# A change to a kernel

A Trainium2 kernel in raw Bass. Each change is traced through the code before it is run; then its result is given, and at the end why.

## The inputs

From the reference program:

~~~python
D_MODEL = 1024
BATCH = 1
SEQ = 256
DEPTH = 1
DEC_BATCH = 8
DEC_SEQ = 8
PAST_LEN = 2048
PAGE_SIZE = 128
D_CONF = D_MODEL
CONF_KERNEL = 31
D_SSM = D_MODEL
SSM_HEAD_DIM = 64
SSM_HEADS = D_SSM // SSM_HEAD_DIM
SSM_GROUPS = 2
SSM_HPG = SSM_HEADS // SSM_GROUPS
SSM_STATE = 128
SSM_CONV = 4
SSD_CHUNK = 128
XBC_DIM = D_SSM + 2 * SSM_GROUPS * SSM_STATE
D_MIX = D_CONF + D_SSM
IN_COLS = 2 * D_CONF + D_SSM + XBC_DIM + SSM_HEADS
MOE_GROUPS = 4
EXPERTS_PER_GROUP = 8
N_EXPERTS = MOE_GROUPS * EXPERTS_PER_GROUP
TOP_K_INNER = 2
D_EXPERT = D_MODEL // 2
EPS = 1e-6
kernel_name = 'hymba_conformer_ssd_hmoe_step'
~~~

The reference program's inputs, by name, type and shape:

~~~text
x_prompt: float32 [1, 256, 1024]
x_sample: float32 [8, 8, 1024]
state_conf_conv: float32 [1, 8, 30, 1024]
state_ssm_conv: float32 [1, 8, 3, 1536]
state_ssm: float32 [1, 8, 16, 64, 128]
ln_mix: float32 [1, 1024]
w_in: float32 [1, 1024, 4624]
conf_dw_w: float32 [1, 31, 1024]
conf_dw_b: float32 [1, 1024]
conf_ln_g: float32 [1, 1024]
conf_ln_b: float32 [1, 1024]
ssm_conv_w: float32 [1, 4, 1536]
ssm_conv_b: float32 [1, 1536]
ssm_dt_bias: float32 [1, 16]
ssm_a_log: float32 [1, 16]
ssm_d: float32 [1, 16]
ssm_norm_g: float32 [1, 1024]
w_out: float32 [1, 2048, 1024]
ln_ffn: float32 [1, 1024]
router_group_w: float32 [1, 1024, 4]
router_group_b: float32 [1, 4]
router_expert_w: float32 [1, 4, 1024, 8]
router_expert_b: float32 [1, 4, 8]
expert_w_gate: float32 [1, 32, 1024, 512]
expert_w_up: float32 [1, 32, 1024, 512]
expert_w_down: float32 [1, 32, 512, 1024]
ln_final: float32 [1024]
~~~

## The kernel

This version passes the check below. Parts that the changes do not touch are left out, as marked.

~~~python
from contextlib import ExitStack
import concourse.bass as bass
from concourse import mybir
ALU = mybir.AluOpType
ACT = mybir.ActivationFunctionType
AX = mybir.AxisListType
F32 = mybir.dt.float32
I32 = mybir.dt.int32
P = 128
D = 1024
KD = D // P
TP = 256
NB, TB = 8, 8
TS = NB * TB
T = TP + TS
TILES = [(0, 128), (128, 128), (256, 64)]
NC = D // P
# ... lines 18 to 20 left out
SH = SW - 1
H, HD, NS, G = 16, 64, 128, 2
XBC = D + 2 * G * NS
XC_N = XBC // P
C_UA, C_UB, C_Z, C_X, C_DT = 0, D, 2 * D, 3 * D, 3 * D + XBC
SEQ_W = HIST + TB
U_W = HIST + TP + NB * SEQ_W
XSEQ_W = SH + TB
X_W = SH + TP + NB * XSEQ_W
EPS = 1e-6
NE, EG, NG = 32, 8, 4
FE = 512
CAP = 64
# ... lines 34 to 36 left out
R = 6
UNIT = 4096
UNITS = ["ub0", "ua0", "ub1", "ua1", "x0", "x1", "x2", "z0", "z1", "o0", "o1", "o2", "o3"]
N_MIX = len(UNITS)
LATE = NE - 8
# ... lines 42 to 46 left out
EXPERT = expert_units()
E_AT = {unit: j for j, unit in enumerate(EXPERT)}
# ... lines 49 to 54 left out
        for c0 in (4 * half, 4 * half + 2):
# ... lines 56 to 112 left out
    for n, (name, _) in enumerate(JOBS):
# ... lines 114 to 131 left out
def moe_jobs():
    tokens = lambda i: [("tokens", (i, h), "xgt", 2 * i + h + 1) for h in range(2)]
    down = lambda i: [("down", 2 * i + j, "yo", 2 * i + j + 1) for j in range(2)]
# ... lines 135 to 146 left out
def build(nc, A, O):
    hn_dram = nc.dram_tensor("hn_scratch", (T, D), F32).ap()
    with ExitStack() as ctx:
# ... lines 150 to 152 left out
        def S(name):
            if name not in sems:
                sems[name] = ctx.enter_context(nc.semaphore("s_" + name))
            return sems[name]
        bank = [ctx.enter_context(nc.psum_tensor(f"bank{i}", [P, 512], F32)) for i in range(8)]
        ring = sb("ring", [P, R, UNIT])
        xv = sb("x_v_y", [P, 3 * D + 2 * NC * T])
        xtf, vy = xv[:, 0:3 * D], xv[:, 3 * D:]
        xt = xtf.rearrange("p (r d) -> p r d", r=3)
        ra = sb("region_a", [P, NC * U_W + KD * T])
        rb = sb("region_b", [P, XC_N * X_W])
        zz = sb("zz", [P, NC, T])
        xcx = sb("xcx", [P, XC_N * (T + SH + TS)])
# ... lines 166 to 170 left out
        zf, vf, xcf, yf = flat(zz), vy[:, 0:NC * T], xcx[:, 0:XC_N * T], vy[:, NC * T:]
        ident = sb("ident", [P, P])
        masks = sb("masks", [P, 5 * P])
        tri, later, before, ones = (masks[:, P * i:P * i + P] for i in range(4))
# ... lines 175 to 185 left out
        ssq = sb("ssq", [P, 8])
        rst = sb("rst", [P, 8])
# ... lines 188 to 192 left out
        u = ra[:, 0:NC * U_W].rearrange("p (c t) -> p c t", c=NC)
        u_seq = u[:, :, HIST + TP:].rearrange("p c (b w) -> p c b w", b=NB)
        ht = ra[:, NC * U_W:].rearrange("p (k t) -> p k t", k=KD)
        xb = rb[:, :].rearrange("p (c t) -> p c t", c=XC_N)
# ... lines 197 to 204 left out
        wdt = xtf[:, 2304:2304 + KD * H].rearrange("p (k h) -> p k h", k=KD)
        us_rows = xcf[0:HIST + TS, 0:D]
        dtr = yf[:, 0:T]
        xdt = [ring[:, 0, 2 * D:3 * D], rb[:, D:2 * D]]
        xdt2 = rb[:, 2 * D:2 * D + 512]
        bm = rb[:, 2560:3072].rearrange("p (b n) -> p b n", b=NB // 2)
        bt = [xtf[:, 2816:3072], rb[:, 3072:3328]]
        bt2 = rb[:, 3584:3712]
        cbm2 = rb[:, 3712:3776]
        cbm = [xsf[:, G * P * r:G * P * r + G * P].rearrange("p (g i) -> p g i", g=G) for r in range(2)]
        seg = [ra[:, H * P * r:H * P * r + H * P].rearrange("p (h i) -> p h i", h=H) for r in range(2)]
        seg2 = ra[:, 4096:4608].rearrange("p (h i) -> p h i", h=H // G)
        yob = ra[:, 4096:4608]
        h0t = [ra[:, D * i:D * i + D] for i in range(4)]
        smask = [ring[:, 5, H * P * r:H * P * r + H * P].rearrange("p (h i) -> p h i", h=H) for r in range(2)]
        smask2 = xtf[:, 2304:2816].rearrange("p (h i) -> p h i", h=H // G)
        xw = [ring[:, 4, D * r:D * r + D] for r in range(2)]
        xw2 = xtf[:, 2304:2816]
        cm = ring[:, 4, 2 * D:2 * D + G * 576].rearrange("p (g x) -> p g x", g=G)
        eb = ring[:, 0, 0:D].rearrange("p (c i) -> p c i", c=NC)
        hp = ring[:, 0, D:2 * D].rearrange("p (c n) -> p c n", c=NC)
        hpt = ring[:, 0, 2 * D:3 * D].rearrange("p (c n) -> p c n", c=NC)
        xcs = ring[:, 0, 3 * D + T:3 * D + T + 5 * P]
        lnr = ring[:, 0, 3 * D:3 * D + T]
        dtk2, dta2, eat, dte2 = (dt2[:, i, :] for i in range(4))
        ebd = sp[:, 0:2, :].rearrange("p a b -> p (a b)")[:, 0:TS].rearrange("p (c b) -> p c b", c=NC)
        h0 = [ring[:, (N_MIX + c // 4) % R, D * (c % 4):D * (c % 4) + D].rearrange("p (b n) -> p b n", b=NB)
              for c in range(NC)]
        vsq = yt
# ... lines 234 to 240 stand in the diff
        hidt_more = xcx[:, 4096:4352].rearrange("p (k s) -> p k s", k=4)
        own_half = [slice(CAP * b, CAP * b + CAP) for b in range(2)]
        sil = [ra[own_half[b], UNIT:UNIT + 512] for b in range(2)]
        hid = [ra[own_half[b], UNIT + 512:UNIT + 1024] for b in range(2)]
        yo = zf[:, D:2 * D]
        yo_more = [zf[0:CAP, 512:1024], zf[0:CAP, 2048:2560]]
        wr = zf[:, 2048:2048 + KD * 36].rearrange("p (k n) -> p k n", k=KD)
        rbias = zf[:, 2336:2372]
        gfin, gfin_few = ra[:, 0:D], ra[:, D:D + 512]
        y_rows, y_few, junk = (vy[:, D:3 * D].rearrange("p (r d) -> p r d", r=2), vy[:, 3 * D:3 * D + 512],
                               vy[:, 3 * D + 512:4 * D])
        at = [UNIT]
        def moe(n):
            at[0] += n
            assert at[0] <= NC * U_W + KD * T
            return ra[:, at[0] - n:at[0]]
# ... lines 257 to 261 left out
        og, sg4, t4 = (r3(moe(3 * NG)) for _ in range(3))
        le, o1, o2, s8, t8 = (r3(moe(3 * EG)) for _ in range(5))
        t32 = r3(moe(3 * NE))
        at[0] = UNIT + 1024
        cols = moe(3 * 16).rearrange("p (n r) -> p n r", r=3)
        val = moe(2 * 3 * 2 * NE).rearrange("p (o u c e) -> p o u c e", o=2, u=3, c=2)
        osel = zf[:, 0:2 * 3 * CAP].rearrange("p (o u s) -> p o u s", o=2, u=3)
        first = zf[:, 2048:2048 + 3 * P].rearrange("p (u s) -> p u s", u=3)
        first_off, first_at = (zf[:, 2048 + 3 * P + 6 * b:2048 + 3 * P + 6 * b + 6].rearrange("p (u j) -> p u j", u=3)
                               for b in range(2))
        slotno = moe(CAP)
# ... lines 273 to 278 left out
        gcur = [moe(1).bitcast(I32) for _ in range(2)]
        mcount = moe(1).bitcast(I32)
        wait_word = moe(6)
# ... lines 282 to 287 stand in the diff
            return bank[M[kind, at] % 3]
        def job_free(pe, kind, at):
            n = M[kind, at]
# ... lines 291 to 295 left out
        def toks(r):
            return slice(TILES[r][0], TILES[r][0] + TILES[r][1])
        def bc(ap, shape):
            return ap.to_broadcast(shape)
        def wait(eng, sem, value):
            if isinstance(value, int) and value <= 0:
                return
            eng.wait_ge(sem, value)
        def wait_apart(eng, sem, value):
            eng.wait_ge(S("ident"), 1)
            eng.wait_ge(sem, value)
# ... lines 307 to 313 left out
        def got(eng, *name):
            eng.wait_ge(filled, J[name] + 1)
# ... lines 316 to 319 left out
        def after_read(eng, *name):
            eng.wait_ge(*read_of(name))
        ring_in = [S(f"ring_in{s}") for s in range(R)]
        def landed(eng, unit):
            n = UNITS.index(unit)
# ... lines 325 to 341 stand in the diff
        w_in = A["w_in"][0].rearrange("(p k) c -> p k c", k=KD)
        w_out = A["w_out"][0].rearrange("(c p) n -> p c n", p=P)
        def expert_src(m, e):
            w = [A["expert_w_gate"], A["expert_w_up"], A["expert_w_down"]][m % 3]
            v = w[0, e] if isinstance(e, int) else w[0, bass.ds(e, 1)].rearrange("e a b -> (e a) b")
            return v.rearrange("(p k) f -> p (k f)", p=P)
        @block.sync
        def _(sp_):
            def load_x(r, sem):
                t0, n = TILES[r]
                src = A["x_prompt"][0, t0:t0 + n, :] if r < 2 else A["x_sample"].rearrange("b t d -> (b t) d")
                sp_.dma_start(xt[0:n, r, :], src).then_inc(sem, 16)
# ... lines 354 to 359 left out
            def slot_free(n):
                if n >= R:
                    old = UNITS[n - R]
                    if old == "o3":
                        sp_.wait_ge(filled, J[("outs",)] + 1)
                    elif old[0] == "o":
                        sp_.wait_ge(S("wo_used"), int(old[1]) + 1)
                    else:
                        sp_.wait_ge(filled, J[last[old]] + 1)
            def load_unit(n):
                kind, i = UNITS[n][:-1], int(UNITS[n][-1])
                if kind == "o":
                    dst, src = ring[:, n % R, :].rearrange("p (c n) -> p c n", c=4), w_out[:, 4 * i:4 * i + 4, :]
                else:
                    c0 = col[kind] + 512 * i
                    dst, src = ring[:, n % R, :].rearrange("p (k c) -> p k c", k=KD), w_in[:, :, c0:c0 + 512]
                if n == 0:
                    sp_.dma_start(dst[:, 0:KD // 2, :], src[:, 0:KD // 2, :]).then_inc(S("first_unit"), 16)
                    dst, src = dst[:, KD // 2:, :], src[:, KD // 2:, :]
                sp_.dma_start(dst, src).then_inc(ring_in[n % R], 16)
            n_o0 = UNITS.index("o0")
            for n in range(n_o0 + 1):
                slot_free(n)
                load_unit(n)
                if n == 1:
                    def ld(dst, src):
                        r0, n_rows = 0, dst.shape[0]
                        while r0 < n_rows:
                            n_ = next(m for m in (112, 16, 8, 4, 2, 1) if m <= n_rows - r0)
                            sp_.dma_start(dst[r0:r0 + n_, :], src[r0:r0 + n_, :]).then_inc(S("par_in"), 16)
# ... lines 390 to 393 left out
                        ld(pst[row:row + 1, :], A[name])
                    ld(sst[0:SW, :], A["ssm_conv_w"][0])
                    ld(sst[SW:SW + 1, :], A["ssm_conv_b"])
# ... lines 397 to 404 stand in the diff
                for c in range(4 * half, 4 * half + 4):
                    sp_.dma_start(h0[c], pair(A["state_ssm"], c)).then_inc(S(f"h0_in{half}"), 16)
            load_states(0)
# ... lines 408 to 422 left out
            load_expert(0)
            for c in range(NC):
                sp_.wait_ge(S("h0_new"), c + 1)
                sp_.dma_start(pair(O["new_ssm_sample"], c), h0[c]).then_inc(S(f"h0_out{c // 4}"), 16)
                if c == 1:
                    slot_free(N_MIX + 2)
                    load_expert(1)
                if c == 3:
                    sp_.wait_ge(S("h0_out0"), 64)
                    load_expert(2)
                if c == 4:
                    slot_free(N_MIX + 3)
                    load_expert(3)
            sp_.wait_ge(filled, J[("sts", NC - 1, 1)] + 1)
            load_x(2, S("x_again"))
# ... lines 438 to 457 stand in the diff
            sp_.wait_ge(S("gu_done"), 1)
            for j in (n_slot, n_slot + 1):
                load_half(j, 1, expert_in[j % n_slot])
            def place_free(j):
                m, e = EXPERT[j - n_slot]
                sp_.wait_ge(S("gu_done") if m < 2 else S("dn_done"), e + 1)
            for j in range(n_slot + 2, len(EXPERT)):
                m, e = EXPERT[j]
                if m == 2 or e < LATE:
                    place_free(j)
                    load_expert(j)
                elif m == 0:
                    for h in range(2):
                        for j_ in (j, j + 1):
                            if h == 0:
                                place_free(j_)
                            load_half(j_, h, S(f"late_half{e}") if h == 0 else expert_in[j_ % n_slot])
# ... lines 475 to 483 left out
            with sp_.If(over > CAP):
                sp_.wait_ge(S("dn_done"), NE)
                with sp_.Fori(0, MAXPASS - 1) as q:
                    with sp_.Fori(0, NE) as e:
                        sp_.wait_ge(S("sl_next"), q * NE + e + 1)
                        for m in range(3):
                            sp_.dma_start(ring[:, m, :], expert_src(m, e)).then_inc(S("sl_w"), 16)
# ... lines 491 to 501 left out
        def _(pool):
# ... lines 503 to 509 left out
            pool.memset(ssq[:, 7:8], EPS).then_inc(S("eps"), 1)
# ... lines 511 to 606 left out
            pool.dma_start(wr[:, :, 0:NG], A["router_group_w"][0].rearrange("(p k) n -> p k n", k=KD))\
                .then_inc(S("wr_in"), 16)
            for g in range(NG):
                pool.dma_start(wr[:, :, NG + EG * g:NG + EG * g + EG],
                               A["router_expert_w"][0, g].rearrange("(p k) n -> p k n", k=KD))\
# ... lines 612 to 616 left out
            pool.iota(slotno.rearrange("p (h j i) -> p h j i", h=2, i=2),
                      [[CAP // 2, 2], [1, CAP // 4], [CAP // 4, 2]], base=0,
                      channel_multiplier=0, allow_small_or_imprecise_dtypes=True)
            pool.iota(desc4, [[-1, NG]], base=NG, channel_multiplier=0, allow_small_or_imprecise_dtypes=True)
            pool.iota(desc8, [[-1, EG]], base=EG, channel_multiplier=0, allow_small_or_imprecise_dtypes=True)
            pool.iota(tokid, [[P, 3]], base=-int(BIG), channel_multiplier=1, allow_small_or_imprecise_dtypes=True)
            pool.iota(tokno, [[1, T]], base=0, channel_multiplier=0, allow_small_or_imprecise_dtypes=True)
# ... lines 624 to 631 stand in the diff
            for i in range(NE // 2):
                wait(pool, S("xg_T"), 2 * i)
                pool.indirect_dma_start(gat, None, hn_dram[:, :],
                                        bass.IndirectOffsetOnAxis(ap=gpair[:, i:i + 1], axis=0),
                                        bounds_check=T - 1, oob_is_err=False).then_inc(S("gath"), 16)
                if i == 0:
                    pool.memset(wait_word[:, 0:1], 0.0).then_inc(S("gath_begun"), 1)
# ... lines 639 to 641 left out
            with pool.If(over > CAP):
                pool.wait_ge(S("xg_T"), NE)
                pool.memset(gat[0:CAP, :], 0.0).then_inc(S("sl_next"), 1)
                with pool.Fori(0, MAXPASS - 1) as q:
                    pool.wait_ge(S("sl_idx"), q + 1)
                    carry_wait(2)
                    with pool.Fori(0, NE) as e:
# ... lines 649 to 652 left out
                        pool.indirect_dma_start(gat[0:CAP, :], None, hn_dram[:, :],
                                                bass.IndirectOffsetOnAxis(ap=gcur[0][0:CAP, 0:1], axis=0),
# ... lines 655 to 659 left out
        def _(pe):
            pe.wait_ge(S("ident"), 1)
            for r, (t0, n) in enumerate(TILES):
                pe.wait_ge(S("xn"), r + 1)
                for q in range(2):
                    pt = take(pe, "xt", r, q)
                    for k in range(4):
                        ins = pe.transpose(pt[:, P * k:P * k + n], xt[0:n, r, 4 * q + k:D:KD], ident[0:n, 0:n])
                    ins.then_inc(filled, 1)
            pe.wait_ge(*read_of(("xt", 2, 1)))
            def project(name, unit, c):
                pt = take(pe, *name)
                first = name == ("in", "b", 0)
                if first:
                    pe.wait_ge(S("first_unit"), 16)
                    w, m = ring[:, 0, :].rearrange("p (k c) -> p k c", k=KD)[:, :, 0:P], P
                else:
                    w, m = landed(pe, unit).rearrange("p (k c) -> p k c", k=KD)[:, :, P * c:P * c + P], P
                for k in range(KD):
                    if first and k == KD // 2:
# ... lines 680 to 899 left out
            for i in range(NB // 2):
                for b in STATE_ORDER[2 * i + 2:2 * i + 4]:
                    states_T(b)
                for g in range(G):
                    for j in range(2):
                        b = STATE_ORDER[2 * i + j]
                        after_read(pe, "h0T", b, g)
                        rows, c0 = TS * g + 32 * j, TS * b + 32 * j
# ... lines 908 to 927 left out
            def out_rows(c, r, q):
                w = landed(pe, f"o{c // 4}").rearrange("p (c n) -> p c n", c=4)[:, c % 4, 512 * q:512 * q + 512]
                mix = vv[:, c, toks(r)] if c < NC else yt[:, c - NC, toks(r)]
                dst = ob[2 * r + q][:, :] if r < 2 else ob[4][64 * q:64 * q + 64, :]
                return pe.matmul(dst, mix, w, start=c == 0, stop=c == 2 * NC - 1)
            for c in range(2 * NC - 4):
# ... lines 934 to 940 left out
                if c % 4 == 3:
                    ins.then_inc(S("wo_used"), 1)
# ... lines 943 to 960 left out
            def h2_T(r):
                n = TILES[r][1]
                pe.wait_ge(S("x2"), r + 1)
                for q in range(2):
                    pt = take(pe, "h2", r, q)
                    for k in range(4):
                        ins = pe.transpose(pt[:, P * k:P * k + n], xt[0:n, r, 4 * q + k:D:KD], ident[0:n, 0:n])
                    ins.then_inc(filled, 1)
            def logits(pt, r):
                t0, n = TILES[r]
                for k in range(KD):
                    if k % 4 == 0:
                        after_read(pe, "h2", r, k // 4)
                    ins = pe.matmul(pt[0:n, 36 * r:36 * r + 36], h2t[:, k, t0:t0 + n], wr[:, k, :],
                                    start=k == 0, stop=k == KD - 1)
# ... lines 976 to 989 left out
            def residual(r, halves=range(2)):
                n = TILES[r][1]
                pe.wait_ge(S("x2"), r + 1)
                for q in halves:
# ... lines 994 to 1001 stand in the diff
                k = TILES[r][1]
                return pe.matmul(pt[:, NE * to:NE * (to + n)].rearrange("p (a e) -> p a e", e=NE), m[0:k, :],
                                 bc(aa[0:k, r:r + 1, :], [k, n, NE]), **st)
# ... lines 1005 to 1010 left out
            residual(2)
            pe.wait_ge(S("first"), 1)
            pt = take(pe, "first")
            for r in range(3):
# ... lines 1015 to 1021 stand in the diff
                    for h in range(2):
                        ins = pe.matmul(pt[CAP * h:CAP * h + CAP, 0:2 * NE], osel[0:n, w, r, :],
# ... lines 1024 to 1029 left out
            pe.wait_ge(free["act"], len([1 for _, who in JOBS if who == "act"]))
            def tokens_T(i, h):
                to = job_free(pe, "tokens", (i, h))
                for k in range(4):
                    ins = pe.transpose(to[:, P * k:P * k + P], gat[:, 4 * h + k:D:KD], ident[:, :])
                ins.then_inc(S("xg_T"), 1)
            def tokens_T_more():
                for k in range(KD):
                    ins = pe.transpose(b_t[:, CAP * k:CAP * k + CAP], gat[0:CAP, k:D:KD], ident[0:CAP, 0:CAP])
# ... lines 1039 to 1041 left out
            def gate_up(to, x, wg, wu, first=False, late=None):
                for k in range(KD):
                    st = dict(start=k == 0, stop=k == KD - 1)
                    if first and k == 4:
                        pe.wait_ge(S("xgt"), 2)
# ... lines 1047 to 1054 stand in the diff
            def hidden_T(i):
                to = job_free(pe, "hidden", i)
                pe.wait_ge(S("hid"), 2 * i + 2)
                for k in range(4):
                    ins = pe.transpose(to[:, P * k:P * k + P], hid_pair[:, k:FE:4], ident[:, :])
                ins.then_inc(S("hid_T"), 1)
            def hidden_T_more():
                for k in range(4):
                    ins = pe.transpose(b_t[:, CAP * k:CAP * k + CAP], hid[0][:, k:FE:4], ident[0:CAP, 0:CAP])
                return ins
            def down(to, x, wd):
# ... lines 1066 to 1078 stand in the diff
                w_down = expert_landed(pe, 2, e)
                pe.wait_ge(S("hidt"), e // 2 + 1)
                down(job_free(pe, "down", e), hidt[:, :, own_half[e % 2]], w_down).then_inc(S("dn_done"), 1)
            def to_tile(rows, of, r, q, end=False):
                t0, n = TILES[r]
                dst = acc[2 * r + q][:, :] if r < 2 else acc[4][TS * q:TS * q + TS, :]
                return pe.matmul(dst, rows[:, t0:t0 + n], of[q][0:rows.shape[0], :], start=False, stop=end)
# ... lines 1086 to 1091 left out
            def combine(i, part):
                if part == 0:
                    pe.wait_ge(S("places"), i + 1)
                    pe.wait_ge(S("yo"), 2 * i + 2)
                ins = to_tokens(back[i % 2], yo_of, (PARTS[:3], PARTS[3:5], PARTS[5:])[part])
                if part == 2:
# ... lines 1098 to 1102 left out
            for i in range(NE // 2):
                for e in (2 * i, 2 * i + 1):
                    if i and e % 2:
                        combine(i - 1, 0)
# ... lines 1107 to 1113 stand in the diff
                    gate_up(to, xgt[:, :, own_half[e % 2]], gate, up, first=e == 0,
                            late=e if e >= LATE else None).then_inc(S("gu_done"), 1)
                more = i + 1 < NE // 2
# ... lines 1117 to 1132 left out
            down_half(job_free(pe, "down", NE - 1), hidt[:, :, own_half[1]], w_down, 0).then_inc(S("dn_half"), 1)
            pe.wait_ge(S("hidt"), NE // 2)
            down_half(job_bank("hidden", NE // 2 - 1), hidt[:, :, own_half[1]], w_down, 1).then_inc(S("dn_done"), 1)
            with pe.If(over > CAP):
                pe.wait_ge(S("yo"), NE)
                with pe.Fori(0, MAXPASS - 1) as q:
                    pe.wait_ge(S("sl_osel"), q + 1)
                    slot_values(b_gu).then_inc(S("sl_slots"), 1)
                    wait_apart(pe, S("sl_idx"), q + 1)
                    with pe.Fori(0, NE) as e:
                        n = q * NE + e
                        pe.wait_ge(S("sl_g"), 16 * (n + 1))
                        carry_wait()
# ... lines 1146 to 1156 stand in the diff
            pe.wait_ge(S("yo"), NE - 1)
            pe.wait_ge(S("yo_half"), 1)
            for r in range(2):
# ... lines 1160 to 1166 left out
        def _(act):
            act.dma_start(lnmix[:, :], A["ln_mix"].rearrange("a (p k) -> (a p) k", k=KD)).then_inc(S("mix_in"), 16)
            act.wait_ge(S("eps"), 1)
            act.activation(rst[:, 7:8], ssq[:, 7:8], ACT.Sqrt)
            for r, (t0, n) in enumerate(TILES):
                act.wait_ge(S(f"x_in{r}"), 16)
                act.activation(yf[0:n, D:2 * D], xt[0:n, r, :], ACT.Square, accum_out=ssq[0:n, r:r + 1])\
                    .then_inc(S("sq"), 1)
                act.wait_ge(S("sq"), r + 1)
                act.activation(rst[:, r:r + 1], ssq[:, r:r + 1], ACT.Sqrt, scale=1.0 / D, bias=ssq[:, 7:8])\
                    .then_inc(S("rt"), 1)
            act.wait_ge(S("rinv_in"), 1)
            act.activation(xt[0:TS, 2, :], xt[0:TS, 2, :], ACT.Copy, scale=rst[0:TS, 5:6]).then_inc(S("xn"), 1)
            act.wait_ge(ring_in[0], 16)
            ld = lambda dst, src: act.dma_start(dst, src).then_inc(S("ssm_in"), 16)
# ... lines 1182 to 1186 left out
            ld(lnffn[:, :], A["ln_ffn"].rearrange("a (p k) -> (a p) k", k=KD))
            def glu_parts(c0):
                for c in (c0, c0 + 1):
# ... lines 1190 to 1192 left out
                for c in (c0, c0 + 1):
                    pt = got(act, "in", "a", c)
                    wait(act, S("glu"), c - 1)
                    act.activation(uac[c % 2], pt[:, 0:T], ACT.Copy).then_inc(free["act"], 1)
            act.wait_ge(filled, J[("xt", 2, 1)] + 1)
# ... lines 1198 to 1201 left out
            act.activation(par[:, :, :], v[:, :, N_SPAR:], ACT.Copy).then_inc(S("par"), 1)
            act.wait_ge(S("consts"), 1)
            def state_cols(v, c0, n):
# ... lines 1205 to 1237 left out
            for c in range(XC_N):
                pt = got(act, "in", "x", c)
                act.activation(xb[:, c, SH:SH + TP], pt[:, 0:TP], ACT.Copy)
                act.activation(xs[:, c, :], pt[:, TP - SH:T], ACT.Copy).then_inc(free["act"], 1)
                if c == 3:
# ... lines 1243 to 1245 left out
                    act.activation(sp[:, 1, :], sp[:, 0, :], ACT.Exp, scale=-1.0).then_inc(S("dt_exp"), 1)
# ... lines 1247 to 1264 left out
            def quarters(name, dst):
                act.activation(dst, got(act, name)[:, 0:T], ACT.Copy, scale=1.0 / 32).then_inc(free["act"], 1)
# ... lines 1267 to 1298 left out
            act.activation(vsq, vv[:, :, :], ACT.Square).then_inc(S("vsq"), 1)
            z_tile(6, ACT.Copy)
# ... lines 1301 to 1304 left out
            act.activation(lnr, got(act, "var")[:, 0:T], ACT.Sqrt, scale=1.0 / D, bias=ssq[:, 7:8])\
                .then_inc(free["act"], 1)
            z_tile(7, ACT.Copy)
            for q in range(2):
                act.activation(yt[:, 4 * q:4 * q + 4, toks(0)], c4(got(act, "yd", 0, q)), ACT.Copy)\
                    .then_inc(free["act"], 1)
            for q in range(2):
                act.activation(hp[:, 4 * q:4 * q + 4, :], c4(got(act, "st", 0, q)), ACT.Copy).then_inc(free["act"], 1)
# ... lines 1313 to 1321 left out
            for q in range(2):
                act.activation(hpt[:, 4 * q:4 * q + 4, :], c4(got(act, "hpT", q)), ACT.Copy).then_inc(free["act"], 1)
# ... lines 1324 to 1326 left out
            def v_silu(c):
                act.activation(vv[:, c, :], vv[:, c, :], ACT.Silu, scale=par[:, c, R_LNG:R_LNG + 1],
# ... lines 1329 to 1331 left out
            for c, b in enumerate(STATE_ORDER):
# ... lines 1333 to 1335 left out
                act.activation(h0t[c % 4][:, 0:512], pt[:, :], ACT.Copy).then_inc(free["act"], 1)
# ... lines 1337 to 1339 left out
            act.activation(sq, yt[:, :, :], ACT.Square).then_inc(S("ysq"), 1)
            quarters("rms4", rs[:, 0, :])
            quarters("rms14", rs[:, 1, :])
            for g, name in enumerate(("rms", "rms1")):
                pt = got(act, name)
                act.activation(rs[:, g, :], pt[:, 0:T], ACT.Sqrt, scale=1.0 / (D // G), bias=ssq[:, 7:8])\
                    .then_inc(free["act"], 1)
# ... lines 1347 to 1353 stand in the diff
                    .then_inc(S("rt2"), 1)
# ... lines 1355 to 1367 stand in the diff
            act.activation(cols[:, M_E, :], cols[:, M_D, :], ACT.Exp).then_inc(S("e_exp"), 1)
            def silu(e):
                b = e % 2
                act.wait_ge(S("gu_done"), e + 1)
                wait(act, S("hid"), e - 1)
                act.activation(sil[b], job_bank("gate", e)[0:CAP, :], ACT.Silu).then_inc(S("sil"), 1)
            def rows_back(e):
                act.wait_ge(S("dn_done"), e + 1)
                pt = job_bank("down", e)
                for q in range(2):
                    ins = act.activation(yo[own_half[e % 2], 512 * q:512 * q + 512],
                                         pt[CAP * q:CAP * q + CAP, :], ACT.Copy)
                ins.then_inc(S("yo"), 1)
            for i in range(NE // 2):
# ... lines 1382 to 1385 left out
                act.activation(hidt, job_bank("hidden", i)[:, :].rearrange("p (k s) -> p k s", k=4), ACT.Copy)\
# ... lines 1387 to 1391 left out
            with act.If(over > CAP):
                with act.Fori(0, MAXPASS - 1) as q:
                    with act.Fori(0, NE) as e:
                        n = q * NE + e
                        act.wait_ge(S("sl_gu"), n + 1)
                        act.activation(sil[0], b_gu[0:CAP, :], ACT.Silu).then_inc(S("sl_sil"), 1)
                        act.wait_ge(S("sl_hT"), n + 1)
                        act.activation(hidt_more, b_t[:, 0:4 * CAP].rearrange("p (k s) -> p k s", k=4), ACT.Copy)\
                            .then_inc(S("sl_hidt"), 1)
            act.activation(ssq[:, 6:7], ssq[:, 7:8], ACT.Sqrt)
            def square3(m, i, to):
                act.wait_ge(S("summed"), i + 1)
                act.activation(junk, acc[m][:, :], ACT.Square, accum_out=to).then_inc(S("sq3"), 1)
                act.wait_ge(S("sq3"), i + 1)
            def part(to, of, rows):
                act.activation(to, of, ACT.Identity, scale=1.0 / D, bias=ssq[rows, 7:8]).then_inc(S("part3"), 1)
            def root(to, of, rest, n):
                act.wait_ge(S("part3"), n)
                act.activation(to, of, ACT.Sqrt, scale=1.0 / D, bias=rest).then_inc(S("rt3"), 1)
            square3(0, 0, ssq[:, 0:1])
            part(rst[:, 7:8], ssq[:, 0:1], slice(0, P))
            square3(2, 1, ssq[:, 1:2])
            part(ssq[:, 5:6], ssq[:, 1:2], slice(0, P))
            square3(1, 2, ssq[:, 3:4])
# ... lines 1416 to 1428 left out
        def _(dve):
# ... lines 1430 to 1455 left out
            dve.reciprocal(rst[:, 5:6], rst[:, 2:3]).then_inc(S("rinv_in"), 1)
# ... lines 1457 to 1459 left out
            def conv(src, dst, w, bias_row, taps, chunks, ready, sem, step, between=None):
                n = 0
                for c0 in range(0, chunks, 2):
# ... lines 1463 to 1465 left out
                    for k in range(taps):
                        for c in (c0, c0 + 1):
                            v, acc = src[:, c, k:k + TP], bank[6 + c % 2][:, 0:TP]
                            o = acc if k < taps - 1 else dst[:, c, 0:TP]
                            if k == 0:
                                wait(dve, sem, c - 1)
                                ins = dve.tensor_scalar(o, v, w[:, c, 0:1], w[:, c, bias_row:bias_row + 1],
                                                        ALU.mult, ALU.add)
                            else:
                                dve.wait_ge(step, n if k == taps - 1 and c > c0 else n - 1)
# ... lines 1476 to 1479 left out
                            else:
                                ins.then_inc(sem, 1)
# ... lines 1482 to 1643 left out
            def inverse(r):
                dve.wait_ge(S("rt2"), r + 1)
                dve.reciprocal(rst[:, 3 + r:4 + r], rst[:, r:r + 1]).then_inc(S("rinv"), 1)
# ... lines 1647 to 1702 left out
            tt_(first.rearrange("p u (j s) -> p u j s", j=2), bc(slotno.unsqueeze(1).unsqueeze(1), [P, 3, 2, CAP]),
                bc(first_at.unsqueeze(3), [P, 3, 2, CAP]), ALU.is_equal).then_inc(S("first"), 1)
# ... lines 1705 to 1717 left out
            tt_(val[:, :, :, 1, :], ee, bc(cols[:, M_W1:M_W2 + 1, :].unsqueeze(3), [P, 2, 3, NE]), ALU.mult)
            after_read(dve, "rank")
            link(dve.tensor_reduce(places_of, tee, AX.X, ALU.add))
# ... lines 1721 to 1726 stand in the diff
            after_read(dve, "first")
            link(dve.tensor_reduce(cols[:, M_T, 0:1], cnt, AX.X, ALU.max))
            dve.tensor_copy(mcount, cols[:, M_T, 0:1]).then_inc(S("count_ready"), 1)
# ... lines 1730 to 1733 left out
            def pair_values(pt):
                for j in range(2):
                    rows = slice(CAP * j, CAP * j + CAP)
# ... lines 1737 to 1739 left out
            def pair_indices(pt):
                for j in range(2):
                    rows = slice(CAP * j, CAP * j + CAP)
# ... lines 1743 to 1752 left out
            def tokens_more():
                return tt_(xgt_more, b_t[:, :].rearrange("p (k s) -> p k s", k=KD),
                           bc(lnffn[:, :].unsqueeze(2), [P, KD, CAP]), ALU.mult)
# ... lines 1756 to 1759 left out
            for i in range(NE // 2):
                wait(dve, S("hid_T"), i)
                for e in (2 * i, 2 * i + 1):
                    dve.wait_ge(S("sil"), e + 1)
                    tt_(hid[e % 2], sil[e % 2], job_bank("gate", e)[CAP:P, :], ALU.mult).then_inc(S("hid"), 1)
# ... lines 1765 to 1770 left out
            def half_back(pt, q):
                for h in range(2):
                    ins = dve.tensor_copy(yo[own_half[1], 512 * q + 256 * h:512 * q + 256 * h + 256],
                                          pt[CAP * h:CAP * h + CAP, 0:256])
# ... lines 1775 to 1782 left out
            half_back(job_bank("down", NE - 1), 0).then_inc(S("yo_half"), 1)
# ... lines 1784 to 1786 left out
            with dve.If(over > CAP):
                dve.wait_ge(S("added"), NE // 2 - 1)
                with dve.Fori(0, MAXPASS - 1) as q:
                    dve.wait_ge(S("sl_next"), q * NE + 1)
                    dve.tensor_scalar(places_of, places_of, -float(CAP), None, ALU.add).then_inc(S("sl_own"), 1)
# ... lines 1792 to 1794 left out
                    slot_indices(b_gu).then_inc(S("sl_idx"), 1)
                    wait_apart(dve, S("sl_idx"), q + 1)
                    with dve.Fori(0, NE) as e:
# ... lines 1798 to 1801 left out
                        tt_(hid[0], sil[0], b_gu[CAP:P, :], ALU.mult).then_inc(S("sl_hid"), 1)
                        places(0, gtok[:, bass.ds(e, 1)], wsl[:, bass.ds(e, 1)]).then_inc(S("sl_places"), 1)
                        dve.wait_ge(S("sl_places"), n + 1)
                        dve.wait_ge(S("sl_dn"), n + 1)
# ... lines 1806 to 1811 left out
            def scaled(dst, m, r, gain):
                stt(dst, acc[m][:, :], rst[:, 3 + r:4 + r], gain, ALU.mult, ALU.mult).then_inc(S("y_final"), 1)
# ... lines 1814 to 1833 left out
    arrays, ins, outs = {}, {}, {}
# ... lines 1835 to 1837 left out
        ins[name] = nc.dram_tensor(f"in_{name}", a.shape, mybir.dt.from_np(a.dtype), kind="ExternalInput").ap()
# ... lines 1839 to 1843 left out
~~~

## The check

Each version is built for the chip and then run in the instruction-level simulator with its race detector on. The run must end, and the outputs must be finite and agree with the reference within bounds. A version can fail by a data race, a semaphore race, a deadlock, NaN or inf, wrong values, a read of memory that it has not written, or a refusal by the build. The simulator fills memory that was never written with NaN and refuses most reads of bytes that still belong to an earlier tile. The race detector takes semaphore waits and drains, with what follows from them, as order. Queue order serves between TensorE's matmuls and transposes, except in the row-tile case below; on another engine it does not order a compute instruction's write after an earlier compute instruction's read, whatever the distance. It also counts as data races, when nothing orders them, two engines on one PSUM bank and 32-partition quadrant, reads included; two matmuls from different row tiles of one tiling mode into one bank and quadrant; and two Pool instructions in which different Q7 cores both read or both write the same 16 partitions, the cores being counted from each operand's start partition. A wait on an engine's compute instruction covers its earlier compute instructions. Most reads of SBUF or PSUM bytes last written under another tensor's name are refused, padding included.

## Change 1, to the kernel above

~~~diff
--- before.py
+++ after.py
@@ -234,7 +234,6 @@
         rs = ra[:, 0:2 * T].rearrange("p (g t) -> p g t", g=G)
         sq = rb[:, 0:NC * T].rearrange("p (c t) -> p c t", c=NC)
         h2t = ra[:, 0:KD * T].rearrange("p (k t) -> p k t", k=KD)
-        hn = vy[:, 0:3 * D].rearrange("p (r d) -> p r d", r=3)
         xgt = zf[:, 0:D].rearrange("p (k s) -> p k s", k=KD)
         xgt_more = zf[:, 0:512].rearrange("p (k s) -> p k s", k=KD)
         hidt = xcx[:, 4096:4608].rearrange("p (k s) -> p k s", k=4)
@@ -282,6 +281,7 @@
         tokno = moe(T)
         back = [masks[:, T * b:T * b + T] for b in range(2)]
         gat = moe(D)
+        hn = [zf[:, 0:D], zf[:, D:2 * D], gat]
         hid_pair = ra[:, UNIT + 512:UNIT + 1024]
         b_gu, b_t, b_dn = bank[0], bank[1], bank[2]
         def job_bank(kind, at):
@@ -325,17 +325,38 @@
             eng.wait_ge(ring_in[n % R], 16 * (n // R + 1))
             return ring[:, n % R, :]
         mix_slot = [ring[:, (N_MIX + m) % R, :] for m in range(R)]
-        e_slot = [xcx[:, 0:UNIT], mix_slot[2], mix_slot[0], mix_slot[3], rb[:, 0:UNIT], mix_slot[1], mix_slot[4],
-                  mix_slot[5], ra[:, 0:UNIT], vy[:, D:D + UNIT], xv[:, 0:UNIT]]
+        x_at, v_at, y_at = (lambda c0, n, o=o: xv[:, o + FE * c0:o + FE * (c0 + n)] for o in (0, 3 * D, 3 * D + NC * T))
+        ra_at = lambda c0, n: ra[:, FE * c0:FE * (c0 + n)]
+        whole = lambda t: [(t, 0, KD)]
+        e_slot = [whole(t) for t in (xcx[:, 0:UNIT], mix_slot[2], mix_slot[0], mix_slot[3], rb[:, 0:UNIT], mix_slot[1],
+                                     mix_slot[4])]
+        e_slot += [[(v_at(0, 5), 0, 5), (ra_at(5, 3), 5, 8)], whole(mix_slot[5]),
+                   [(y_at(0, 5), 0, 5), (ra_at(0, 3), 5, 8)], [(ra_at(3, 2), 0, 2), (x_at(0, 6), 2, 8)]]
         n_slot = len(e_slot)
         expert_in = [S(f"expert_in{s}") for s in range(n_slot)]
+        def pieces(j, a=0, b=KD):
+            return [(t[:, FE * (max(a, c0) - c0):FE * (min(b, c1) - c0)], max(a, c0), min(b, c1))
+                    for t, c0, c1 in e_slot[j % n_slot] if max(a, c0) < min(b, c1)]
+        def chunk_of(slot, c, c0=0, n=FE):
+            t, first_c, _ = next(part for part in slot if part[1] <= c < part[2])
+            return t[:, FE * (c - first_c) + c0:FE * (c - first_c) + c0 + n]
+        def own_parts(j):
+            m, e = EXPERT[j]
+            if j == n_slot - 1:
+                return [(0, 2), (2, 4), (4, KD)]
+            if j in (n_slot, n_slot + 1) or (m < 2 and e >= LATE):
+                return [(KD // 2, KD)]
+            return [(0, KD)]
+        landed_at = {}
+        for j in range(len(EXPERT)):
+            landed_at[j] = landed_at.get(j - n_slot, 0) + sum(len(pieces(j, a, b)) for a, b in own_parts(j))
+        def half_pieces(e):
+            return sum(len(pieces(E_AT[m, e], 0, KD // 2)) for m in range(2))
         def expert_landed(eng, m, e):
             j = E_AT[m, e]
-            if j == n_slot - 2:
-                eng.wait_ge(S("tenth_half"), 16)
             if j in (n_slot, n_slot + 1):
                 eng.wait_ge(S("first_halves"), 32)
-            eng.wait_ge(expert_in[j % n_slot], 16 * (j // n_slot + 1))
+            eng.wait_ge(expert_in[j % n_slot], 16 * landed_at[j])
             return e_slot[j % n_slot]
         ctx.enter_context(nc.allow_non_contiguous_dma(reason="small parameters and state rows"))
         block = ctx.enter_context(nc.Block())
@@ -397,8 +418,11 @@
                     ld(sstate, A["state_ssm_conv"][0].rearrange("b t c -> (b t) c"))
                     for h in range(2):
                         ld(cstate[h], A["state_conf_conv"][0, 4 * h:4 * h + 4].rearrange("b t c -> (b t) c"))
+            def load_part(j, a, b, sem):
+                for dst, c0, c1 in pieces(j, a, b):
+                    sp_.dma_start(dst, expert_src(*EXPERT[j])[:, FE * c0:FE * c1]).then_inc(sem, 16)
             def load_expert(j):
-                sp_.dma_start(e_slot[j % n_slot], expert_src(*EXPERT[j])).then_inc(expert_in[j % n_slot], 16)
+                load_part(j, 0, KD, expert_in[j % n_slot])
             pair = lambda t, c: t[0, :, 2 * c:2 * c + 2].rearrange("b h p n -> (h p) b n")
             def load_states(half):
                 slot_free(N_MIX + half)
@@ -438,20 +462,23 @@
             load_expert(4)
             sp_.wait_ge(S("h0_out1"), 64)
             load_expert(5)
-            for m in range(4, R):
-                slot_free(N_MIX + m)
-                load_expert(m + 2)
+            slot_free(N_MIX + 4)
+            load_expert(6)
+            sp_.wait_ge(S("wo_used"), 2)
+            load_expert(7)
+            slot_free(N_MIX + 5)
+            load_expert(8)
+            load_part(9, 0, 5, expert_in[9])
             sp_.wait_ge(filled, J[("lg2",)] + 1)
-            load_expert(n_slot - 3)
+            load_part(9, 5, KD, expert_in[9])
+            load_part(10, 0, 2, expert_in[10])
+            sp_.wait_ge(S("hn_out"), 48)
+            sp_.wait_ge(S("kept0"), 1)
+            load_part(10, 2, 4, expert_in[10])
+            sp_.wait_ge(S("kept"), 1)
+            load_part(10, 4, KD, expert_in[10])
             def load_half(j, h, sem):
-                part = slice(UNIT // 2 * h, UNIT // 2 * h + UNIT // 2)
-                sp_.dma_start(e_slot[j % n_slot][:, part], expert_src(*EXPERT[j])[:, part]).then_inc(sem, 16)
-            sp_.wait_ge(S("hn_out"), 48)
-            load_half(n_slot - 2, 0, S("tenth_half"))
-            sp_.wait_ge(S("gath_begun"), 1)
-            load_half(n_slot - 2, 1, expert_in[n_slot - 2])
-            sp_.wait_ge(S("kept"), 1)
-            load_expert(n_slot - 1)
+                load_part(j, KD // 2 * h, KD // 2 * h + KD // 2, sem)
             sp_.wait_ge(S("gu_half"), 1)
             for j in (n_slot, n_slot + 1):
                 load_half(j, 0, S("first_halves"))
@@ -624,8 +651,8 @@
             pool.memset(halfrow, 0.0)
             pool.memset(gidx, int(BIG)).then_inc(S("rconst"), 1)
             pool.wait_ge(filled, J[("outs",)] + 1)
+            pool.wait_ge(S("hn_out"), 48)
             link(pool.memset(gat, 0.0))
-            pool.wait_ge(S("hn_out"), 48)
             pool.wait_ge(S("idx"), 1)
             def carry_wait(w):
                 pool.tensor_tensor(wait_word[:, w:w + 1], halfrow, halfrow, ALU.add)
@@ -994,8 +1021,7 @@
                     dst = acc[2 * r + q][:, :] if r < 2 else acc[4][TS * q:TS * q + TS, :]
                     ins = pe.matmul(dst, ident[0:n, 0:n], xt[0:n, r, 512 * q:512 * q + 512], start=True, stop=False)
                 return ins
-            residual(0)
-            residual(1, [0])
+            residual(0).then_inc(S("kept0"), 1)
             pe.wait_ge(S("chosen"), 1)
             pt = take(pe, "rank")
             def counts(m, r, to, n=1, **st):
@@ -1015,7 +1041,7 @@
                 n = TILES[r][1]
                 ins = pe.matmul(pt[:, 0:1], first[0:n, r, :], tokid[0:n, r:r + 1], start=r == 0, stop=r == 2)
             ins.then_inc(filled, 1)
-            residual(1, [1]).then_inc(S("kept"), 1)
+            residual(1).then_inc(S("kept"), 1)
             def slot_values(pt):
                 for n_, (r, w) in enumerate([(r, w) for r in range(3) for w in range(2)]):
                     n = TILES[r][1]
@@ -1047,8 +1073,8 @@
                     if late is not None and k == 4:
                         expert_landed(pe, 0, late)
                         expert_landed(pe, 1, late)
-                    pe.matmul(to[0:CAP, :], x[:, k, :], wg[:, FE * k:FE * k + FE], **st)
-                    ins = pe.matmul(to[CAP:P, :], x[:, k, :], wu[:, FE * k:FE * k + FE], **st)
+                    pe.matmul(to[0:CAP, :], x[:, k, :], chunk_of(wg, k), **st)
+                    ins = pe.matmul(to[CAP:P, :], x[:, k, :], chunk_of(wu, k), **st)
                     if first and k == 3:
                         ins.then_inc(S("gu_half"), 1)
                 return ins
@@ -1066,13 +1092,12 @@
                 for k in range(4):
                     for q in range(2):
                         ins = pe.matmul(to[CAP * q:CAP * q + CAP, :], x[:, k, :],
-                                        wd[:, D * k + 512 * q:D * k + 512 * q + 512], start=k == 0, stop=k == 3)
+                                        chunk_of(wd, 2 * k + q), start=k == 0, stop=k == 3)
                 return ins
             def down_half(to, x, wd, q):
                 for k in range(4):
                     for h in range(2):
-                        c0 = D * k + 512 * q + 256 * h
-                        ins = pe.matmul(to[CAP * h:CAP * h + CAP, 0:256], x[:, k, :], wd[:, c0:c0 + 256],
+                        ins = pe.matmul(to[CAP * h:CAP * h + CAP, 0:256], x[:, k, :], chunk_of(wd, 2 * k + q, 256 * h, 256),
                                         start=k == 0, stop=k == 3)
                 return ins
             def expert_down(e):
@@ -1107,7 +1132,7 @@
                     if e < LATE:
                         gate, up = expert_landed(pe, 0, e), expert_landed(pe, 1, e)
                     else:
-                        pe.wait_ge(S(f"late_half{e}"), 32)
+                        pe.wait_ge(S(f"late_half{e}"), 16 * half_pieces(e))
                         gate, up = (e_slot[E_AT[m, e] % n_slot] for m in range(2))
                     to = job_free(pe, "gate", e)
                     pe.wait_ge(S("xgt"), 2 * i + 2 if e else 1)
@@ -1146,11 +1171,11 @@
                         tokens_T_more().then_inc(S("sl_xT"), 1)
                         pe.wait_ge(S("sl_x"), n + 1)
                         pe.wait_ge(S("sl_w"), 48 * (n + 1))
-                        gate_up(b_gu, xgt_more, ring[:, 0, :], ring[:, 1, :]).then_inc(S("sl_gu"), 1)
+                        gate_up(b_gu, xgt_more, whole(ring[:, 0, :]), whole(ring[:, 1, :])).then_inc(S("sl_gu"), 1)
                         wait_apart(pe, S("sl_hid"), n + 1)
                         hidden_T_more().then_inc(S("sl_hT"), 1)
                         pe.wait_ge(S("sl_hidt"), n + 1)
-                        down(b_dn, hidt_more, ring[:, 2, :]).then_inc(S("sl_dn"), 1)
+                        down(b_dn, hidt_more, whole(ring[:, 2, :])).then_inc(S("sl_dn"), 1)
                         wait_apart(pe, S("sl_y"), n + 1)
                         to_tokens(back[0][0:CAP, :], yo_more).then_inc(S("sl_back"), 1)
             pe.wait_ge(S("places"), NE // 2)
@@ -1347,7 +1372,7 @@
             def square2(r):
                 n = TILES[r][1]
                 act.wait_ge(S("x2"), r + 1)
-                act.activation(zf[0:n, 0:D], xt[0:n, r, :], ACT.Square, accum_out=ssq[0:n, r:r + 1])\
+                act.activation(hn[r][0:n, :], xt[0:n, r, :], ACT.Square, accum_out=ssq[0:n, r:r + 1])\
                     .then_inc(S("sq2"), 1)
                 act.wait_ge(S("sq2"), r + 1)
                 act.activation(rst[:, r:r + 1], ssq[:, r:r + 1], ACT.Sqrt, scale=1.0 / D, bias=ssq[:, 7:8])\
@@ -1355,13 +1380,13 @@
             def normed(r):
                 n = TILES[r][1]
                 act.wait_ge(S("rinv"), r + 1)
-                act.activation(hn[0:n, r, :], xt[0:n, r, :], ACT.Copy, scale=rst[0:n, 3 + r:4 + r])\
+                act.activation(hn[r][0:n, :], xt[0:n, r, :], ACT.Copy, scale=rst[0:n, 3 + r:4 + r])\
                     .then_inc(S("hn"), 1)
             for r, (t0, n) in enumerate(TILES):
                 square2(r)
                 normed(r)
                 act.wait_ge(S("hn"), r + 1)
-                act.dma_start(hn_dram[t0:t0 + n, :], hn[0:n, r, :]).then_inc(S("hn_out"), 16)
+                act.dma_start(hn_dram[t0:t0 + n, :], hn[r][0:n, :]).then_inc(S("hn_out"), 16)
             act.wait_ge(S("g_in"), 1)
             act.activation(sg4[:, :, :], sg4[:, :, :], ACT.Exp).then_inc(S("g_exp"), 1)
             act.wait_ge(S("e_in"), 1)
@@ -1721,6 +1746,7 @@
             def slot_select():
                 return tt_(osel.rearrange("p o u s -> p (o u) s"), bc(slotno.unsqueeze(1), [P, 6, CAP]),
                            bc(places_of.rearrange("p n r -> p (n r)").unsqueeze(2), [P, 6, CAP]), ALU.is_equal)
+            dve.wait_ge(S("hn_out"), 48)
             slot_select().then_inc(S("osel"), 1)
             dve.wait_ge(S("idx"), 1)
             dve.sem_inc(free["dve"], 1)
~~~

### Trace

1. Hunks in order.
- `hn` over `vy[:, 0:3*D]` removed.
- `hn = [zf[:, 0:D], zf[:, D:2*D], gat]` added.
- `e_slot` becomes lists of (piece, first chunk, end chunk). Slots 7, 9 and 10 are split over v, y, x and `ra`. New: `pieces`, `chunk_of`, `own_parts`, `landed_at`, `half_pieces`. `tenth_half` is gone.
- SP: `load_part`, and new order and waits for loads 6 to 10. The wait on `gath_begun` goes, `kept0` comes.
- Pool: the wait on `hn_out` moves before `memset(gat)`.
- PE: `residual(0)` increments `kept0`, and both halves of `residual(1)` come later.
- PE: weights are read through `chunk_of`; the late wait becomes `16 * half_pieces(e)`; the overflow path uses `whole(...)`.
- ACT: `square2` and `normed` write `hn[r]`, and the DMA reads it.
- DVE: wait `hn_out` 48 before `slot_select`.

2. Geometry. `xv` has 3072 + 5120 = 8192 columns. x is 0:3072 (6 chunks of 512), v is 3072:5632 (5) and y is 5632:8192 (5). Slot 7 is v plus `ra` 2560:4096. Slot 9 is y plus `ra` 0:1536. Slot 10 is `ra` 1536:2560 plus x. These are disjoint, and each has 8 chunks. The default `o=o` fixes each lambda's base. `ra` from 4096 up (`moe`) is untouched.

3. Do the pieces carry the right data? `pieces(9, 0, 5)` gives y alone and `pieces(9, 5, 8)` gives `ra` 0:1536. `pieces(10, 2, 4)` gives `x[0:1024]`, and `pieces(10, 4, 8)` gives `x[1024:3072]`. Sources are cut at the same chunk numbers. Gate and up: `chunk_of(wg, k)` equals the old `FE*k`. Down: chunk `2*k+q` starts at 512(2k+q) = `D*k+512*q`, the old offset; the half form adds 256h inside a chunk, so no piece is crossed. Closed.

4. Counts. j=7: two DMAs, wait 32. j=9: two, wait 32. j=10: `own_parts` gives three, wait 48. j=11 and 12 are in slots 0 and 1, whole: first halves give 32 on `first_halves`, and the second half adds 16 to 16. j=18 in slot 7, if an ordinary load, adds two: 64. For a late unit in slot 7, chunks 0:4 are one piece and 4:8 are two. In slot 10, 0:4 is two pieces and 4:8 one. `half_pieces` and `landed_at` use the same function as `load_half`, so they agree. The Trainium skill's DMA page warns that several DMAs on one semaphore can make an intermediate value ambiguous. Each wait here is for the full sum of the DMAs issued, and the next load into a slot comes after `place_free`, or for units 11 and 12 after the waits on `gu_half` and `gu_done`, hence after PE's wait. No semaphore race.

5. Is v free when load 7 starts? SP has passed `slot_free(17)`, whose old unit is UNITS[11] = o2, so `wo_used` >= 3; the added wait for 2 is weaker. v is read through `vv[:, c]` for c < 8, by the matmuls that read o0 and o1. The inner loop is left out, but the printed `slot_free` already lets those weights be overwritten on `wo_used` 1 and 2, so the increments stand for all their readers. ACT's writes of v precede the matmuls. Old `hn` no longer lies there. Closed.

6. Is `ra` 2560:4096 free then? `h2t` ends at 2560 and `rs` at 640. `h0t` and `seg` reach 4096, but PE read them for the states and y, before the output matmuls on c >= 8 that `wo_used` 3 covers. No printed later reader exists.

7. y is loaded after `slot_free(18)`, the wait for `("outs",)`, so the `yt` reads are over. `ra` 0:2560 is loaded after `lg2` is filled, when `h2t` has been read. `x[0:1024]` is row tile 0. Its readers are ACT's `normed(0)`, covered by `hn_out` 48, and `residual(0)`, covered by `kept0`. Tiles 1 and 2 are read by `residual(1)` and `residual(2)`; `kept` is on the last matmul of `residual(1)`, later on PE than `residual(2)`. Closed.

8. Does moving `residual(1, [0])` hurt its bank? Its accumulator bank was already occupied across `rank` and `first`, so those jobs cannot live there. The later `start=True` comes before any `to_tile` with `start=False`, since experts start afterwards. `residual` returns its last matmul for `then_inc`.

9. New `hn` buffers. `hn[0]` is zf 0:1024, `hn[1]` zf 1024:2048. `wr` begins at 2048, so router weights survive. Is z dead when `square2(1)` writes 1024:2048? It waits `x2` >= 2, after outputs from `yt`, and the rms over all of `yt` needs all gating done. `square2` and `normed` write the same buffer, separated by the `sq2`, `rt2`, `rinv` chain. Three separate buffers mean no square overwrites a DMA source.

10. Who overwrites `hn` next? `osel` is zf 0:384; DVE now waits `hn_out` 48 directly before it. `xgt` comes later on DVE. `yo` on ACT overwrites `hn[1]`: Pool waited `hn_out` 48 before gathering, and the chain gather, transposes, `xgt`, gate, down, `dn_done` reaches ACT. Ordered. `first` is at 2048 and up, clear of all three.

11. `hn[2]` is `gat`, 64 rows. ACT writes it after `x2` 3, later than the outputs that formerly released `gat` to Pool. Pool's memset now follows `hn_out` 48, so the DMA has read it. `hn_dram` is complete before the gather, as before. `gat` does not overlap `tokno` or other `moe` tiles allocated after the reset to `UNIT + 1024`.

12. Deadlock? SP waits `lg2`, `hn_out`, `kept0`, `kept`. ACT issues the three output DMAs from `x2` and `rinv` only, and DVE's new wait comes after it has made `rinv`. PE reaches `kept` without any of loads 9 or 10. Removing the wait on `gath_begun` leaves only an unused increment; y was already free by step 7. No cycle.

13. Ending. `gfin` and `gfin_few` cover `ra` 0:1536, now slot 9. With 96 units the last in slot 9 is j=86, against j=85 for old slot 8. The wait before loading the gains is left out, so it cannot be settled here. `y_rows` covers vy 1024:3072, now in slots 7 and 9; the last unit in slot 7 is j=95. `scaled` follows the `summed` and `rt3` chain, which needs every down product, so that is ordered. `junk` is written after `summed`, likewise.

14. Overflow path: `whole(ring[:, m, :])` gives one piece of 8 chunks, with the same addresses and the unchanged `sl_w` count of 48.

15. No printed line yields a fault. The riskiest new access is the early load 7 into v, closed by `slot_free(N_MIX + 4)` and `wo_used`; next is `osel` over `hn[0]`, closed by DVE's wait on `hn_out` 48. The residual risk is a data race on the gain load into `ra`, whose wait is unseen. The forecast is a pass.

Verdict before the run: it passes the check (chance of passing: 76 in 100).

### Result

The version passed the check. It also gave the right result on a Trainium2 chip.

## Why change 1 passed

A near version failed with a data race:

~~~text
RaceCondition: Single-core race (core 0)
WRITE(zz) without proper synchronization with prior op READ(zz) that updates s_hn_out to 16, but this WRITE only waited on s_hn_out >= 0. The prior op is SDMA packets on HWDGE queue of Activation (qActDynamicHW) engines 0,1,2,3,4,5,6,7,8,9,10,11,12,13,14,15 (#21 on engine 0).
Prior Instruction I-3906 : ACT DMACopy wait:S[s_hn]>=1 out=[dt.float32@hn_scratch_set:[[1024, 128], [1, 1024]]] in=[dt.float32@zz_set:[[2560, 128], [1, 1024]]] queue=qActDynamicHW mode=Copy oob_is_err=True cce_op=AluOpType.bypass single_packet=False ant_dge_precooked=True  update:S[s_hn_out]+=16
[cut]
~~~

From that version to this one:

~~~diff
--- before.py
+++ after.py
@@ -1373,5 +1373,5 @@
                 n = TILES[r][1]
                 act.wait_ge(S("x2"), r + 1)
-                act.activation(zf[0:n, 0:D], xt[0:n, r, :], ACT.Square, accum_out=ssq[0:n, r:r + 1])\
+                act.activation(hn[r][0:n, :], xt[0:n, r, :], ACT.Square, accum_out=ssq[0:n, r:r + 1])\
                     .then_inc(S("sq2"), 1)
                 act.wait_ge(S("sq2"), r + 1)
~~~

The easiest place to break was the `zz` buffer while ACT loops over the three token tiles. `hn[0]` is `zf[:, 0:D]`, and `act.dma_start(hn_dram[t0:t0 + n, :], hn[r][0:n, :])` still reads it after ACT has gone on to the next tile. ACT does not wait on `hn_out` in that loop.

In the near version, `square2(r)` wrote its throwaway squares to `zf[0:n, 0:D]` for every `r`. The message names the reader: I-3906, with `wait:S[s_hn]>=1`, reading 1024 columns of `zz` over 128 partitions. That is tile 0's store. The writer is cut from the message, but the only line that differs is the square's destination, so the writer is a later tile's square; `square2(1)` comes first. The message says that it had waited on `s_hn_out >= 0` only.

Here the squares go to `hn[r][0:n, :]`. `square2(1)` writes `zf[:, D:2 * D]` and `square2(2)` writes `gat`, so neither touches a buffer whose store is in flight. Within one tile the `sq2`, `rt2`, `rinv` chain orders square before normed copy. Before the change `hn` lay in `vy`, so squares in `zf` were harmless.

The deciding rule comes from the message: a compute engine's later write to bytes that a DMA reads must be ordered after that DMA's completion. A write to other bytes needs no such wait.

The trace in hindsight. The forecast was right. Step 9 decided it: "Three separate buffers mean no square overwrites a DMA source", which is exactly the near version's fault. Recounted: the readers listed in step 7 leave out, among others, `square2(0)` and PE's `h2_T(0)`; these two come earlier on their engines and are covered by the same waits. Step 15 ranked the load into v as the riskiest access, but the near run shows the square's destination was the tighter spot. Steps 5, 11, 12 and 13 leaned on left-out lines: the matmuls before the printed `wo_used` increment, where `gat` begins, whether anything else used `gath_begun`, and the wait before the gain load. The simulator pass settles these for the checker, the gain load doubt of step 13 included; the chip run adds only a right result.

To carry over. When a DMA's source is moved into memory that a loop also uses as scratch, check the next trip's scratch write against the store still in flight, and look for a wait on its completion semaphore or a separate buffer.
